# A change to a kernel

A Trainium2 kernel in raw Bass. Each change is traced through the code before it is run; then its result is given, and at the end why.

## The inputs

From the reference program:

~~~python
D_MODEL = 1024
BATCH = 1
SEQ = 512
DEPTH = 1
DILATED_GROUPS = ((128, 1), (512, 4), (2048, 16))
N_ATT_GROUPS = 3
ATT_HEADS_PER_GROUP = 4
ATT_HEAD_DIM = 128
ATT_WIDTH = N_ATT_GROUPS * ATT_HEADS_PER_GROUP * ATT_HEAD_DIM
ATT_OUT_WIDTH = ATT_HEADS_PER_GROUP * ATT_HEAD_DIM
ATT_Q_BLOCK = 128
ROPE_THETA = 500000.0
ROPE_DIMS = ATT_HEAD_DIM // 4
MLSTM_HEADS = 4
MLSTM_WIDTH = D_MODEL
MLSTM_HEAD_DIM = MLSTM_WIDTH // MLSTM_HEADS
MLSTM_CHUNK = 64
CONV_WIDTH = 4
D_FF = ((8 * D_MODEL // 3 + 127) // 128) * 128
RMS_EPS = 1e-6
COL_SIZES = (ATT_WIDTH, ATT_WIDTH, ATT_WIDTH, 2 * MLSTM_WIDTH, MLSTM_WIDTH, MLSTM_WIDTH,
             MLSTM_HEADS, MLSTM_HEADS, D_MODEL, D_MODEL)
IN_WIDTH = 3 * ATT_WIDTH + 4 * MLSTM_WIDTH + 2 * MLSTM_HEADS + 2 * D_MODEL
DEPTH_2 = 2
N_MIXERS = 2
N_HEADS = 16
HEAD_DIM = 64
N_KV_HEADS = 4
GROUP = N_HEADS // N_KV_HEADS
IDX_HEADS = 8
IDX_DIM = 64
TOPK_MAX = 256
Q_BLOCK = 128
ROPE_THETA_2 = 10000.0
CONV_WIDTH_2 = 3
def setup_inputs(seed=0):
    out = dict(first_inputs(seed))
    for name, value in second_inputs(seed + 1).items():
        if name != "x":
            out[name + "_2"] = value
    return out
def setup_inputs(seed=0):
    import zlib
    import numpy as np
    out = dict(_drawn_inputs(seed))
    spreads = {}
    factors = {'conv_b': 8.0,
     'mlstm_i_bias': 64.0,
     'ffn2_post_g': 3.201,
     'norm1_g_2': 6.359,
     'norm2_g_2': 8.0,
     'attn_q_norm_g_2': 8.0,
     'attn_k_norm_g_2': 8.0,
     'idx_k_ln_g_2': 8.0,
     'idx_k_ln_b_2': 8.0}
    for name, (base, spread) in spreads.items():
        noise = np.random.default_rng([zlib.crc32(name.encode()), seed]).standard_normal(out[name].shape)
        drawn = base * np.exp(spread * noise) if base else spread * noise
        out[name] = __import__('jax').numpy.asarray(drawn.astype(out[name].dtype))
    for name, factor in factors.items():
        out[name] = (out[name] * factor).astype(out[name].dtype)
    return out
~~~

## The kernel

This version passes the check below. Parts that the changes do not touch are left out, as marked.

~~~python
from contextlib import ExitStack
import numpy as np
import concourse.bass as bass
from concourse import mybir
F32 = mybir.dt.float32
F32R = mybir.dt.float32r
I32 = mybir.dt.int32
ALU = mybir.AluOpType
ACT = mybir.ActivationFunctionType
AX = mybir.AxisListType
P = 128
T = 512
D = 1024
DK = D // P
FF = 2816
FK = FF // P
EPS = 1e-6
NEG = -3.0e38
MASKED = -1.0e30
NRAW = 4
NSPL = 3
INV_2PI = 0.15915494309189535
PI_A = 6.28125
PI_B = 1.9350051879882812e-03
PI_C = 3.0199157663446332e-07
PI = 3.141592653589793
ROUND = 12582912.0
SIN_MAX = 3.1415925
C_ID, C_ONE, C_EPS, C_INVF, C_LOW, C_TRI, C_B64, C_R1, C_R2, C_SEL = (
    0, 128, 256, 257, 260, 388, 516, 644, 676, 804)
C_N = 1316
# ... lines 32 to 57 left out
    ang = (np.arange(T, dtype=np.float32)[None, :] * f1[np.arange(32) % 16][:, None]).astype(np.float32)
    cs = np.concatenate([np.cos(ang), np.sin(ang)], axis=1).astype(np.float32)
    return c, cs, fm
class Ring:
    def __init__(self, aps):
        self.aps, self.free, self.n = list(aps), [None] * len(aps), 0
    def take(self):
        i = self.n % len(self.aps)
        self.n += 1
        return i, self.aps[i], self.free[i]
class Queues:
    def __init__(self, sems):
        self.sems = sems
        self.ops = {e: [] for e in ("pe", "act", "dve", "pool", "sp")}
        self.count = {s: 0 for s in sems}
        self.seen = {e: {} for e in self.ops}
    def put(self, eng, fn, a, k, w, sem, step):
        q, seen = self.ops[eng], self.seen[eng]
        for t in w:
            if t is not None and seen.get(t[0], 0) < t[1]:
                seen[t[0]] = t[1]
                q.append(("wait", self.sems[t[0]], t[1]))
        if sem is None:
            q.append(("op", fn, a, k, None, 0))
            return None
        self.count[sem] += step
        q.append(("op", fn, a, k, self.sems[sem], step))
        return (sem, self.count[sem])
    def now(self):
        return [(s, self.count[s]) for s in ("pe", "act", "dve", "pool")]
    def run(self, eng, e):
        for op in self.ops[eng]:
            if op[0] == "wait":
                e.wait_ge(op[1], op[2])
            else:
                ins = op[1](*op[2], **op[3])
                if op[4] is not None:
                    ins.then_inc(op[4], op[5])
class Split:
    def __init__(self, hi, lo):
        self.hi, self.lo, self.tok, self.hi_tok = hi, lo, {}, {}
def program(nc, q, mem, A, out, cst, cs_tab, fm_tab, plan):
    chunks = []
    V, S, G, PE, SP = nc.vector, nc.scalar, nc.gpsimd, nc.tensor, nc.sync
    def dve(fn, *a, w=(), **k):
        return q.put("dve", fn, a, k, w, "dve", 1)
    def act(fn, *a, w=(), **k):
        return q.put("act", fn, a, k, w, "act", 1)
    def pool(fn, *a, w=(), **k):
        return q.put("pool", fn, a, k, w, "pool", 1)
    def mm(o, l, r, start, stop, w=(), done=False):
        return q.put("pe", PE.matmul, (o, l, r), dict(start=start, stop=stop), w, "pe" if done else None, 1)
    def tr(o, i, ident, w=(), done=False):
        return q.put("pe", PE.transpose, (o, i, ident), {}, w, "pe" if done else None, 1)
    def load(o, i, sem, w=(), eng="sp"):
        fn = SP.dma_start if eng == "sp" else G.dma_start
        return q.put(eng, fn, (o, i), {}, w, sem, 16)
    C = mem["C"]
    ident, ones = C[:, C_ID:C_ID + P], C[:, C_ONE:C_ONE + P]
    eps = C[:, C_EPS:C_EPS + 1]
    X, HH, HL, F16 = mem["X"], mem["HH"], mem["HL"], mem["F16"]
    TS = mem["TS"]
    PS = mem["PS"]
    VT, MOD, SM = mem["VT"], mem["MOD"], mem["SM"]
    bfree = [None] * 8
    def bank(b):
        return PS[:, b, :]
    st = dict(use=0, dma=0, spl=0, hold=False, pool=False)
    raw_tok, spl_tok, pe_done = {}, {}, {}
    RAW, WH, WL = mem["RAW"], mem["WH"], mem["WL"]
    def issue_dma(j):
        pieces, nk = plan[j]
        r = j % NRAW
        for c0, ap in pieces:
            n = ap.shape[1]
            tok = load(RAW[:, r, 0:nk, c0:c0 + n], ap.rearrange("(k p) n -> p k n", p=P), f"raw{r}",
                       w=[spl_tok.get(j - NRAW)])
        raw_tok[j] = tok
    def issue_split(j):
        pieces, nk = plan[j]
        r, s = j % NRAW, j % NSPL
        wd = max(c0 + ap.shape[1] for c0, ap in pieces)
        prev = pe_done.get(j - NSPL)
        t = act(S.activation, WH[:, s, 0:nk, 0:wd], RAW[:, r, 0:nk, 0:wd], ACT.Copy, w=[raw_tok[j], prev])
        e, fn = (pool, G.tensor_tensor) if st["pool"] else (dve, V.tensor_tensor)
        spl_tok[j] = e(fn, WL[:, s, 0:nk, 0:wd], RAW[:, r, 0:nk, 0:wd],
                         WH[:, s, 0:nk, 0:wd].bitcast(F32), ALU.subtract, w=[t, raw_tok[j], prev])
# ... lines 145 to 157 left out
    def use(pieces, nk):
        i = st["use"]
        st["use"] += 1
        chunks.append((pieces, nk))
        if plan is None:
            return i, WH[:, 0], WL[:, 0], None
        advance(i)
        s = i % NSPL
        return i, WH[:, s], WL[:, s], spl_tok[i]
    def wslice(w, r0, nk, c0, n):
        return [(0, w[r0:r0 + nk * P, c0:c0 + n])]
    background = []
    def pump():
        for g in list(background):
            try:
                next(g)
            except StopIteration:
                background.remove(g)
    def drain():
        while background:
            pump()
    busy = [False] * 8
    def grab(pool_):
        while True:
            for b in pool_:
                if not busy[b]:
                    busy[b] = True
                    pool_.remove(b)
                    pool_.append(b)
                    return b
            yield
    def release(b, t):
        bfree[b] = t
        busy[b] = False
    def fm(pieces, nk, x, kt0, b, first=True, last=True, n=P):
        i, wh, wl, wt = use(pieces, nk)
        o = PS[0:n, b, :]
        for k in range(nk):
            kk = kt0 + k
            w = [wt, x.tok.get(kk)] + ([bfree[b]] if first and k == 0 else [])
            end = last and k == nk - 1
            mm(o, wh[:, k, 0:n], x.hi[:, kk, :], first and k == 0, False, w=w)
            mm(o, wh[:, k, 0:n], x.lo[:, kk, :], False, False)
            t = mm(o, wl[:, k, 0:n], x.hi[:, kk, :], False, end, done=k == nk - 1)
            if k == nk - 1:
                pe_done[i] = t
            if k % 2:
                pump()
        ada_step()
        return t
    def fm_head(chs, x, each=None, after=None):
        used = [use(pieces, DK) for pieces, _ in chs]
        for k in range(DK):
            if each:
                each(k)
            for (_, b), (i, wh, wl, wt) in zip(chs, used):
                w = [wt, x.hi_tok.get(k)] + ([bfree[b]] if k == 0 else [])
                mm(bank(b), wh[:, k, :], x.hi[:, k, :], k == 0, False, w=w)
                mm(bank(b), wl[:, k, :], x.hi[:, k, :], False, False)
            toks = []
            for (_, b), (i, wh, wl, wt) in zip(chs, used):
                t = mm(bank(b), wh[:, k, :], x.lo[:, k, :], False, k == DK - 1, w=[x.tok.get(k)], done=k == DK - 1)
                toks.append(t)
                if k == DK - 1:
                    pe_done[i] = t
            if after:
                after(k)
        for _ in chs:
            ada_step()
        if plan is not None:
            advance(st["use"])
        return toks
    def tm(pieces, x, b, n, c0=0):
        i, wh, wl, wt = use(pieces, DK)
        for tb in range(4):
            o = PS[:, b, tb * n:(tb + 1) * n]
            ts = slice(tb * P, (tb + 1) * P)
            for k in range(DK):
                w = [wt, x.tok[k]] + ([bfree[b]] if tb == 0 and k == 0 else [])
                mm(o, x.hi[:, k, ts], wh[:, k, c0:c0 + n], k == 0, False, w=w)
                mm(o, x.lo[:, k, ts], wh[:, k, c0:c0 + n], False, False)
                t = mm(o, x.hi[:, k, ts], wl[:, k, c0:c0 + n], False, k == DK - 1, done=tb == 3 and k == DK - 1)
        pe_done[i] = t
        return t
    XR, VS = mem["XR"], mem["VS"]
    def rows(ap):
        if len(ap.shape) == 2:
            return ap.rearrange("a (r c) -> (a r) c", c=P)
        return ap.rearrange("a j (r c) -> (a j r) c", c=P)
# ... lines 247 to 254 left out
    col, n_all, sizes, t_vs = {}, 0, [], [None] * 4
    def load_stage(g, eng):
        nonlocal n_all
        r = 0
# ... lines 259 to 269 left out
    t_c = load(C[:, 0:C_LOW], cst[:, 0:C_LOW], "c")
# ... lines 271 to 274 left out
    IB, FB = mem["IB"], mem["FB"]
# ... lines 276 to 278 left out
    def vec(name, k=0):
        c = col[name] + k
        return VT[:, c:c + 1]
# ... lines 282 to 285 left out
    CA, ADA, ASUM = mem["CA"], mem["ADA"], mem["ASUM"]
    ada = dict(n=0, sum=None, read=None, ca=None, mod=None)
    ada_in, ada_done = {}, {}
    def ada_load(m):
        if m < 192:
            c, k = (m // 8) % 12, m % 8
            ada_in[m] = load(ADA[:, m % 2, :], A["ada_w_2"][m // 96][k * P:(k + 1) * P, c * 512:(c + 1) * 512],
                             f"ada{m % 2}", w=[ada_done.get(m - 2)])
    def ada_step():
# ... lines 295 to 307 left out
        if m < 192:
# ... lines 309 to 312 left out
            else:
                src = ADA[:, m % 2, :]
                t = pool(G.tensor_scalar, src, src, CA[:, k:k + 1], None, ALU.mult, w=w)
                t = pool(G.tensor_tensor, ASUM[:, :], ASUM[:, :], src, ALU.add, w=[t])
            ada["sum"] = ada_done[m] = t
            ada_load(m + 2)
        ada["n"] += 1
    for m in range(2):
        ada_load(m)
    sq = Ring([TS[:, 4, :], TS[:, 5, :]])
    nt = Ring([TS[:, i, :] for i in range(4)])
    acc, diag, RC = TS[:, 6, :], TS[:, 7, :], mem["RC"]
    ss = dict(tok=None, n=0, free=None, pre=None, rc=None)
    x_tok = [None] * DK
    RB, CB = 4, 5
    def sqrt_table():
        ss["pre"] = act(S.activation, RC[:, 4:5], eps, ACT.Sqrt, w=[t_c, ss["pre"]])
    def sumsq(src, w):
        if ss["n"] == 0:
            t0 = act(S.activation, acc, src, ACT.Square, w=list(w) + [ss["free"]])
            ss["tok"] = t0
            sqrt_table()
        else:
            i, ap, fr = sq.take()
            t0 = act(S.activation, ap, src, ACT.Square, w=list(w) + [fr])
            if ss["n"] == DK - 1:
                ss["last"] = i, ap, t0
            else:
                ss["tok"] = sq.free[i] = dve(V.tensor_tensor, acc, acc, ap, ALU.add, w=[t0, ss["tok"]])
        ss["n"] += 1
        return t0
    def column_sums(src, first, last, w):
        for tb in range(4):
            t = q.put("pe", PE.matmul, (PS[:, CB, tb:tb + 1], src[:, tb * P:(tb + 1) * P], ones[:, 0:1]),
                      dict(start=first and tb == 0, stop=last, skip_group_check=True),
                      list(w) + ([bfree[CB]] if first else []), "pe" if tb == 3 else None, 1)
        return t
    def rstd_rows():
        if ss["n"]:
            i, ap, t = ss["last"]
            column_sums(acc, True, False, [ss["tok"], t_c])
            t = column_sums(ap, False, True, [t])
            ss["free"], ss["n"] = t, 0
            sq.free[i] = t
        else:
            t = ss["sums"]
        t = act(S.activation, RC[:, 0:4], PS[:, CB, 0:4], ACT.Sqrt, bias=eps, scale=1.0 / D, w=[t, ss["rc"]])
        bfree[CB] = t
        t = dve(V.reciprocal, RC[:, 0:4], RC[:, 0:4], w=[t])
        w = [t] + q.now()
        for tb in range(4):
            t = dve(V.tensor_scalar, diag[:, tb * P:(tb + 1) * P], ident, RC[:, tb:tb + 1], None, ALU.mult, w=w)
        ss["rc"] = t
        if plan is not None and st["use"] < len(plan):
            advance(st["use"])
        return t
    def rstd_bank(t):
        return mm(bank(RB), ones, diag, True, True, w=[t, bfree[RB]], done=True)
    def finish_rstd():
        return rstd_bank(rstd_rows())
    H = Split(HH, HL)
    def normed(t_r, gain, shift=None, t_g=None):
        def each(k):
            i, ap, fr = nt.take()
            t = dve(V.scalar_tensor_tensor, ap, X[:, k, :], gain(k), bank(RB), ALU.mult, ALU.mult, w=[t_r, t_g, x_tok[k], fr])
            bfree[RB] = t
            if shift is None:
                t2 = act(S.activation, HH[:, k, :], ap, ACT.Copy, w=[t])
            else:
                t2 = act(S.activation, HH[:, k, :], ap, ACT.Identity, bias=shift(k), w=[t])
            H.hi_tok[k] = t2
            hi = HH[:, k, :].bitcast(F32)
            if k % 2:
                if shift is not None:
                    t2 = act(S.activation, ap, ap, ACT.Identity, bias=shift(k), w=[t2])
                t3 = pool(G.tensor_tensor, HL[:, k, :], ap, hi, ALU.subtract, w=[t2, t])
            elif shift is None:
                t3 = dve(V.tensor_tensor, HL[:, k, :], ap, hi, ALU.subtract, w=[t2, t])
            else:
                t3 = dve(V.scalar_tensor_tensor, HL[:, k, :], ap, shift(k), hi, ALU.add, ALU.subtract, w=[t2, t])
            nt.free[i] = t3
            H.tok[k] = t3
        return each
    def scaled(k, src, w, gain):
        t = H.hi_tok[k] = act(S.activation, HH[:, k, :], src, ACT.Copy, scale=gain(k), w=w)
        t = H.tok[k] = dve(V.scalar_tensor_tensor, HL[:, k, :], src, gain(k), HH[:, k, :].bitcast(F32),
                           ALU.mult, ALU.subtract, w=[t] + list(w))
        return t
    def split_to(x, k, src, w, cols=slice(0, T)):
        hi, lo = x.hi[:, k, cols], x.lo[:, k, cols]
        t = act(S.activation, hi, src, ACT.Copy, w=w)
        t = dve(V.tensor_tensor, lo, src, hi.bitcast(F32), ALU.subtract, w=[t] + list(w))
        x.tok[k] = t
        return t
    HG = mem["HG"]
    def turn_vectors(g):
        c0, n = sizes[g]
        t = tr(PS[:, 7, c0:c0 + n], VS[0:n, g, :], C[0:n, C_ID:C_ID + n], w=[t_vs[g], t_c, bfree[7]], done=True)
        bfree[7] = dve(V.tensor_copy, VT[:, c0:c0 + n], PS[:, 7, c0:c0 + n], w=[t])
        return bfree[7]
    def turn_x(k):
        b = 1 + k % 4
        for tb in range(4):
            t = tr(PS[:, b, tb * P:(tb + 1) * P], XR[:, tb, k * P:(k + 1) * P], ident,
                   w=[t_x, t_c, bfree[b]], done=tb == 3)
        x_tok[k] = t
    t_v = turn_vectors(0)
    ada["ca"] = act(S.activation, CA[:, :], VT[:, col["c_2"]:col["c_2"] + 8], ACT.Silu, w=[t_v])
    for k in range(4):
        turn_x(k)
    sqrt_table()
    if plan is not None:
        issue_split(0)
        st["spl"] = 1
    def first_tile(k):
        if k == 4 and plan is not None:
            st["hold"] = False
            advance(0)
        b = 1 + k % 4
        t = scaled(k, bank(b), [x_tok[k], t_v], lambda j: vec("ffn1_pre_g", j))
        t = x_tok[k] = dve(V.tensor_copy, X[:, k, :], bank(b), w=[x_tok[k]])
        bfree[b] = t
    def first_sums(k):
        square_sum(k)
        if k < 4:
            turn_x(k + 4)
    def square_sum(k):
        i, ap, fr = sq.take()
        t = act(S.activation, ap, X[:, k, :], ACT.Square, w=[x_tok[k], fr])
        ss["sums"] = sq.free[i] = column_sums(ap, k == 0, k == DK - 1, [t])
    U = Split(mem["UH"], mem["UL"])
    silu_r = Ring([TS[:, 0, :], TS[:, 1, :]])
    prod_r = Ring([TS[:, 2, :], TS[:, 3, :]])
    RS = TS[:, 8, :]
    def ffn_up(wg, wu, each, after=None, heads=2, scale=False, between=None):
        t = {}
        before = q.now()
        order = [(n, w) for n in range(FK) for w in range(2)]
        def chunk(n, w):
            return wslice((wg, wu)[w], 0, DK, n * P, P), (2 * n) % 4 + w
        for key, tok in zip(order, fm_head([chunk(*o) for o in order[:heads]], H, each, after)):
            t[key] = tok
        if scale:
            tr_ = rstd_rows()
            for n, w in order[heads:4]:
                c, b = chunk(n, w)
                t[n, w] = fm(c, DK, H, 0, b)
            tr_ = rstd_bank(tr_)
            t_rs = bfree[RB] = act(S.activation, RS, bank(RB), ACT.Copy, w=[tr_] + before)
        for i in range(2):
            silu_r.free[i], prod_r.free[i] = nt.free[i], nt.free[2 + i]
        for n in range(FK):
            for w in range(2):
                if (n, w) not in t:
                    c, b = chunk(n, w)
                    t[n, w] = fm(c, DK, H, 0, b)
            bg, bu = (2 * n) % 4, (2 * n) % 4 + 1
            i, s_ap, fr = silu_r.take()
            if scale:
                ts_ = bfree[bg] = dve(V.tensor_tensor, s_ap, bank(bg), RS, ALU.mult, w=[t[n, 0], fr, t_rs] + before)
                ts_ = act(S.activation, s_ap, s_ap, ACT.Silu, w=[ts_])
            else:
                ts_ = bfree[bg] = act(S.activation, s_ap, bank(bg), ACT.Silu, w=[t[n, 0], fr] + before)
            j, p_ap, fr = prod_r.take()
            if scale:
                tp = bfree[bu] = dve(V.tensor_tensor, p_ap, RS, bank(bu), ALU.mult, w=[t[n, 1], fr, t_rs])
                tp = dve(V.tensor_tensor, p_ap, p_ap, s_ap, ALU.mult, w=[ts_, tp])
            else:
                tp = bfree[bu] = dve(V.tensor_tensor, p_ap, s_ap, bank(bu), ALU.mult, w=[ts_, t[n, 1], fr])
            silu_r.free[i] = tp
            prod_r.free[j] = split_to(U, n, p_ap, [tp])
            if between and n == 3:
                between()
        for i in range(2):
            nt.free[i], nt.free[2 + i] = silu_r.free[i], prod_r.free[i]
    def ffn_down(wd, n, b):
        for c, nk in ((0, 8), (8, 8), (16, 6)):
            t = fm(wslice(wd, c * P, nk, n * P, P), nk, U, c, b, first=c == 0, last=c == 16)
        return t
    def keep_f(n, b, t, gain):
        t0 = act(S.activation, F16[:, n, :], bank(b), ACT.Copy, scale=gain(n), w=[t] + gk["hg"])
        bfree[b] = sumsq(bank(b), [t, t0])
    def residual_tile(t_r, k):
        i, ap, fr = nt.take()
        t = dve(V.tensor_tensor, ap, F16[:, k, :], bank(RB), ALU.mult, w=[t_r, fr])
        bfree[RB] = t
        e, fn = (pool, G.tensor_tensor) if k % 2 else (dve, V.tensor_tensor)
        nt.free[i] = x_tok[k] = e(fn, X[:, k, :], X[:, k, :], ap, ALU.add, w=[t])
    def ffn_first(each, after, heads, wg, wu, wd, post, between=None):
        ffn_up(wg, wu, each, after, heads, True, between)
        for n in range(DK):
            keep_f(n, n % 4, ffn_down(wd, n, n % 4), lambda k: HG[:, post + k:post + k + 1])
    def later_vectors():
        for g in range(1, 4):
            t = turn_vectors(g)
        gk["hg"] = []
        for j, name in enumerate(("ffn1_post_g", "ffn2_post_g")):
            gk["hg"].append(dve(V.tensor_scalar, HG[:, 8 * j:8 * j + 8], VT[:, col[name]:col[name] + 8], 0.5, None,
                                ALU.mult, w=[t]))
    gk = {}
    ffn_first(first_tile, first_sums, 1, A["ffn1_w_gate"][0], A["ffn1_w_up"][0], A["ffn1_w_down"][0], 0, later_vectors)
    t_r = finish_rstd()
    for k in range(DK):
        residual_tile(t_r, k)
        square_sum(k)
    t_r = finish_rstd()
    CS1, FMT = mem["CS1"], mem["FMT"]
    before = q.now()
    t_cs = load(CS1[0:32, :], cs_tab, "cs", w=before, eng="pool")
    t_fm = load(FMT[:, :], fm_tab, "fm", w=before, eng="pool")
    w_in = A["w_in"][0]
    SETS = mem["SETS"]
    set_free = [[], []]
    AT, ML, MG = Split(mem["ATH"], mem["ATL"]), Split(mem["MLH"], mem["MLL"]), Split(mem["MGH"], mem["MGL"])
    lb = Ring([0, 1])
    def lbank():
        return lb.take()[1]
    XB = [5, 6]
    def gates():
        ig, xf, nz, lf, cb = (TS[0:4, i, :] for i in range(5))
        t_ig = dve(V.tensor_scalar, ig, PS[0:4, gk["bi"], :], IB[:, 0:1], None, ALU.add, w=[gk["ti"], t_ib] + before)
        bfree[gk["bi"]] = t_ig
        t = dve(V.tensor_scalar, xf, PS[0:4, gk["bf"], :], FB[:, 0:1], None, ALU.add, w=[gk["tf"], t_ib])
        bfree[gk["bf"]] = t
        t1 = act(S.activation, nz, xf, ACT.Abs, w=[t])
        t1 = act(S.activation, nz, nz, ACT.Exp, scale=-1.0, w=[t1])
        t1 = act(S.activation, nz, nz, ACT.Ln, bias=C[0:4, C_ONE:C_ONE + 1], w=[t1])
# ... lines 540 to 542 left out
        t_av = dve(V.tensor_tensor, ig, ig, cb, ALU.subtract, w=[t, t_ig])
        gk["mx"] = dve(V.tensor_tensor_scan, MX, ig, ig, 0.0, ALU.max, ALU.max, w=[t_av])
        t = dve(V.tensor_tensor, EM, cb, MX, ALU.add, w=[gk["mx"]])
        gk["em"] = act(S.activation, EM, EM, ACT.Exp, scale=-1.0, w=[t])
        for _ in range(8):
            yield
# ... lines 549 to 551 left out
                   w=[t_av, bfree[b]], done=sb == 3)
        t = dve(V.tensor_copy, AVT[:, :], PS[:, b, 0:16], w=[t])
        release(b, t)
        gk["avt"] = t
    MX, EM = TS[0:4, 7, :], TS[0:4, 8, :]
    AVT = mem["AVT"]
    gk["bi"], gk["bf"] = lbank(), lbank()
    gk["ti"], gk["tf"] = fm_head(
        [(wslice(w_in, 0, DK, 8704, P), gk["bi"]), (wslice(w_in, 0, DK, 8708, P), gk["bf"])],
        H, normed(t_r, lambda k: vec("mix_pre_g", k)))
    for e in ("pe", "act", "dve", "pool"):
        q.ops[e].append(("wait", q.sems["c2"], t_c2[1]))
    background.append(gates())
    pump()
    nt.free[0:4] = [None] * 4
    rope_t = Ring([TS[:, 5, :], TS[:, 6, :]])
    def rope_first(dst, t, tok, key):
        x = yield from grab(XB)
        t2 = mm(PS[0:32, x, :], C[0:32, C_R1:C_R1 + 32], dst[0:32, :], True, True, w=[t, bfree[x]], done=True)
        i, ap, fr = rope_t.take()
        t3 = dve(V.tensor_tensor, ap[0:32, :], PS[0:32, x, :], CS1[0:32, T:2 * T], ALU.mult, w=[t2, fr, t_cs] + before)
        release(x, t3)
        t4 = dve(V.tensor_tensor, dst[0:32, :], dst[0:32, :], CS1[0:32, 0:T], ALU.mult, w=[t, t2])
        t4 = dve(V.tensor_tensor, dst[0:32, :], dst[0:32, :], ap[0:32, :], ALU.add, w=[t4, t3])
        rope_t.free[i] = t4
        tok[key] = [t, t4]
    def to_tokens(dst, t, tok, key):
        b = yield from grab(XB)
        for tb in range(4):
            t2 = tr(PS[:, b, tb * P:(tb + 1) * P], dst[:, tb * P:(tb + 1) * P], ident, w=[t, bfree[b]], done=tb == 3)
        t2 = act(S.activation, dst, bank(b), ACT.Copy, w=[t2])
        release(b, t2)
        tok[key] = [t2]
    def att_project(hd, s, tok):
        free = set_free[s]
        for g in range(3):
            for which, base in ((0, 0), (1, 1536), (2, 3072)):
                key = 2 * g + which if which < 2 else 6 + g
                dst = SETS[:, s, key, :]
                b = lbank()
                t = fm(wslice(w_in, 0, DK, base + (4 * g + hd) * P, P), DK, H, 0, b)
                t = act(S.activation, dst, bank(b), ACT.Copy, w=[t] + free)
                bfree[b] = t
                background.append((rope_first if which < 2 else to_tokens)(dst, t, tok, key))
    sm_n = [0]
    def small():
        c = sm_n[0] % 32
        sm_n[0] += 1
        return SM[:, 2 * c:2 * c + 1]
    pt_r = Ring([TS[:, 3, :], TS[:, 4, :]])
    att = dict(s_free=[bfree[2], bfree[3], bfree[4]], p_free=None)
    SCALE = float(P) ** -0.5
    def attention(hd, s, tok):
# ... lines 605 to 607 left out
        for tb in range(4):
            W = (tb + 1) * P
# ... lines 610 to 648 left out
        free = set_free[s]
# ... lines 650 to 734 left out
        for _ in range(3):
# ... lines 736 to 746 left out
    tok = None
    for n in range(8):
        todo, tok = tok, {}
# ... lines 750 to 756 left out
    before = q.now()
    gate_r = Ring([SETS[:, 0, 8, :], CS1[:, 0:T], CS1[:, T:2 * T]])
    t1_tok = []
    def gated_branch(n, gc, w, x, nk, b):
        t = fm(wslice(w_in, 0, DK, gc + n * P, P), DK, H, 0, b)
        i, ap, fr = gate_r.take()
        t = act(S.activation, ap, bank(b), ACT.Sigmoid, w=[t, fr] + before)
        bfree[b] = t
        b2 = lbank()
        t2 = fm(wslice(w, 0, nk, n * P, P), nk, x, 0, b2)
        return i, ap, t, b2, t2
    for n in range(DK):
        i, ap, t, b2, t2 = gated_branch(n, 8712, wa, AT, 4, lbank())
        t = dve(V.tensor_tensor, T1[:, n, :], ap, bank(b2), ALU.mult, w=[t, t2] + set_free[0] + before)
        gate_r.free[i] = bfree[b2] = t
        t1_tok.append(t)
    drain()
    before = q.now()
    gate_r = Ring([TS[:, i, :] for i in range(4)])
    for n in range(DK):
        i, ap, t, b2, t2 = gated_branch(n, 9736, wm, ML, 8, lbank())
        t = dve(V.tensor_tensor, ap, ap, bank(b2), ALU.mult, w=[t, t2])
        bfree[b2] = t
        t = dve(V.tensor_tensor, ap, ap, T1[:, n, :], ALU.add, w=[t, t1_tok[n]])
        gate_r.free[i] = split_to(MG, n, ap, [t] + before)
    w_out = A["w_out"][0]
    for n in range(DK):
        keep_f(n, n % 4, fm(wslice(w_out, 0, DK, n * P, P), DK, MG, 0, n % 4), lambda k: vec("mix_post_g", k))
    nt.free[0:4] = gate_r.free
    t_r = finish_rstd()
    sqrt_table()
    def second_tile(k):
        residual_tile(t_r, k)
        scaled(k, X[:, k, :], [x_tok[k]], lambda j: vec("ffn2_pre_g", j))
    ffn_first(second_tile, square_sum, 2, A["ffn2_w_gate"][0], A["ffn2_w_up"][0], A["ffn2_w_down"][0], 8)
    t_r = finish_rstd()
    for k in range(DK):
        residual_tile(t_r, k)
        square_sum(k)
    def mods(l, j, t):
        o = 96 + 16 * l + 8 * j
        sh, gt = 48 * l + 24 * j, 48 * l + 24 * j + 16
        g0 = col[("norm1_g_2", "norm2_g_2")[j]] + 8 * l
        t = dve(V.scalar_tensor_tensor, MOD[:, o:o + 8], MOD[:, sh + 8:sh + 16], 1.0, VT[:, g0:g0 + 8],
                ALU.add, ALU.mult, w=[t])
        return (t, lambda k: MOD[:, o + k:o + k + 1], lambda k: MOD[:, sh + k:sh + k + 1],
                lambda k: MOD[:, gt + k:gt + k + 1])
    while ada["n"] <= 192:
        ada_step()
    t_mod = ada["mod"]
    t_g, gain, shift, gate = mods(0, 0, t_mod)
    POSI = mem["POSI"]
    t_pos = load(POSI[:, :], A["positions_2"][0:1, :].to_broadcast([P, T]), "pos", w=q.now(), eng="pool")
    t_r = finish_rstd()
    w_att = A["attn_w_in_2"][0]
    head_banks = [lbank(), lbank()]
    head_toks = fm_head(list(zip([[(0, w_att[:, 2048:2112]), (64, w_att[:, 2048:2112])],
                                  wslice(w_att, 0, DK, 1536, P)], head_banks)),
                        H, normed(t_r, gain, shift, t_g))
    CS2 = mem["CS2"]
    before = q.now()
    pf, ang, kr, tmp = (TS[:, i, :] for i in range(4))
    cosT, sinT = CS2[:, 0, :], CS2[:, 1, :]
    t = dve(V.tensor_copy, pf, POSI[:, :], w=[t_pos] + before)
    t_pf = t
    t = dve(V.tensor_scalar, ang, pf, C[:, C_INVF:C_INVF + 1], None, ALU.mult, w=[t])
    t = dve(V.tensor_scalar, kr, ang, INV_2PI, ROUND, ALU.mult, ALU.add, w=[t])
    t = dve(V.tensor_scalar, kr, kr, ROUND, None, ALU.subtract, w=[t])
    for p in (PI_A, PI_B, PI_C):
        t = dve(V.scalar_tensor_tensor, ang, kr, -p, ang, ALU.mult, ALU.add, w=[t])
    t1 = dve(V.tensor_scalar, sinT, ang, SIN_MAX, -SIN_MAX, ALU.min, ALU.max, w=[t])
    t2 = dve(V.tensor_scalar, ang, ang, PI / 2, None, ALU.add, w=[t1])
    t2 = dve(V.tensor_scalar, tmp, ang, PI, -2.0 * PI, ALU.is_gt, ALU.mult, w=[t2])
    t2 = dve(V.tensor_tensor, ang, ang, tmp, ALU.add, w=[t2])
    t2 = dve(V.tensor_scalar, cosT, ang, SIN_MAX, -SIN_MAX, ALU.min, ALU.max, w=[t2])
    t1 = act(S.activation, sinT, sinT, ACT.Sin, w=[t1, t2])
    t_cs2 = act(S.activation, cosT, cosT, ACT.Sin, w=[t2])
    nt.free[0:4] = [t2] * 4
    QT, KD, VV, QI, KI = mem["QT"], mem["KD"], mem["VV"], mem["QI"], mem["KI"]
    MASK, WI, SCW = mem["MASK"], mem["WI"], mem["SCW"]
    O = Split(mem["OH"], mem["OL"])
    B64 = C[:, C_B64:C_B64 + P]
    before = q.now()
    xr = Ring([TS[:, 0, :], TS[:, 1, :], ADA[:, 0, :], ADA[:, 1, :]])
    s2r = Ring([TS[:, 2, :], TS[:, 7, :], ASUM[:, :]])
    rr = Ring([TS[:, 3, :], TS[:, 4, :]])
    t_ki, t_qi, t_q, t_k, t_vv = {}, {}, {}, {}, {}
    def rope(x_ap, i, t_x_, dst, toks, key):
        b = yield from grab(XB)
        t = mm(bank(b), C[:, C_R2:C_R2 + P], x_ap, True, True, w=[t_x_, bfree[b]], done=True)
        j, ap, fr = rr.take()
        t2 = dve(V.tensor_tensor, ap, bank(b), sinT, ALU.mult, w=[t, fr, t_cs2])
        release(b, t2)
        t3 = dve(V.tensor_tensor, dst, x_ap, cosT, ALU.mult, w=[t, t_x_, t_cs2] + before)
        t3 = dve(V.tensor_tensor, dst, dst, ap, ALU.add, w=[t3, t2])
        rr.free[j] = xr.free[i] = t3
        xr_busy[i] = False
        toks[key] = t3
    xr_busy = [False] * 4
    def take_x():
        while xr_busy[xr.n % 4]:
            pump()
        i, x, fr = xr.take()
        xr_busy[i] = True
        return i, x, fr
    def project(c0, scale=1.0, head=None):
        if head is None:
            b = lbank()
            t = fm(wslice(w_att, 0, DK, c0, P), DK, H, 0, b)
        else:
            b, t = head_banks[head], head_toks[head]
        i, x, fr = take_x()
        t2 = act(S.activation, x, bank(b), ACT.Copy, scale=scale, w=[t, fr] + before)
        bfree[b] = t2
        return i, x, b, t, t2
    def index_key(i, x, t):
        xbk = yield from grab(XB)
        t2 = mm(bank(xbk), B64, x, True, True, w=[t, bfree[xbk]], done=True)
        t = dve(V.scalar_tensor_tensor, x, bank(xbk), -1.0 / 64.0, x, ALU.mult, ALU.add, w=[t2, t])
        release(xbk, t)
        j, s2, fr = s2r.take()
        t2 = act(S.activation, s2, x, ACT.Square, w=[t, fr] + before)
        yield
        xbk = yield from grab(XB)
        t2 = mm(bank(xbk), B64, s2, True, True, w=[t2, bfree[xbk]], done=True)
        t2 = act(S.activation, s2, bank(xbk), ACT.Sqrt, bias=eps, scale=1.0 / 64.0, w=[t2])
        release(xbk, t2)
        t2 = dve(V.reciprocal, s2, s2, w=[t2])
        t = dve(V.tensor_tensor, x, x, s2, ALU.mult, w=[t, t2])
        s2r.free[j] = t
        t = dve(V.tensor_scalar, x, x, vec("idx_k_ln_g_2"), vec("idx_k_ln_b_2"), ALU.mult, ALU.add, w=[t])
        for _ in range(5):
            yield
        yield from rope(x, i, t, KI[:, :], t_ki, 0)
    st["pool"] = True
    i, x, b, _, t = project(2048, head=0)
    background.append(index_key(i, x, t))
    for c in range(4):
        i, x, b, _, t = project(1536 + c * P, head=1 if c == 0 else None)
        background.append(rope(x, i, t, QI[:, c, :], t_qi, c))
        if c == 1:
            b = lbank()
            t = tm(wslice(w_att, 0, DK, 2112, 8), H, b, 8)
            t_wi = dve(V.tensor_scalar, WI[:, :], PS[:, b, 0:32], float(8 ** -0.5 * 64 ** -0.5), None, ALU.mult, w=[t] + before)
            bfree[b] = t_wi
# ... lines 902 to 906 left out
    GT, EQ = TS[:, 8, :], SCW[:, 2, :]
    def indexer():
# ... lines 909 to 911 left out
        for tb in range(1, 4):
            W = (tb + 1) * P
# ... lines 914 to 950 left out
    ix = indexer()
    background.append(ix)
    def q_tile(c, i, x, t, j, s2, t2):
        for tb in range(4):
            o = tb * 16 + 2 * c
            t2 = mm(PS[:, 7, o:o + 2], s2[:, tb * P:(tb + 1) * P], B64[:, 0:P:64], True, True, w=[t2, bfree[7]], done=tb == 3)
        s2r.free[j] = t_rq[0] = t2
        yield from rope(x, i, t, QT[:, c, :], t_q, c)
    def k_tile(c, i, x, t, j, s2, t2):
        xbk = yield from grab(XB)
        t2 = mm(bank(xbk), B64, s2, True, True, w=[t2, bfree[xbk]], done=True)
        t2 = act(S.activation, s2, bank(xbk), ACT.Sqrt, bias=eps, scale=1.0 / 64.0, w=[t2])
        release(xbk, t2)
        t2 = dve(V.reciprocal, s2, s2, w=[t2])
        t = dve(V.tensor_tensor, x, x, s2, ALU.mult, w=[t, t2])
        s2r.free[j] = t
        for _ in range(5):
            yield
        kt, tk = mem["KT"][:, c, :], {}
        yield from rope(x, i, t, kt, tk, 0)
        for j in range(2):
            src = kt[64 * j:64 * j + 64, :]
            act(S.activation, KD[0:64, 2 * c + j, :], src, ACT.Copy, w=[tk[0]])
            t_k[2 * c + j] = act(S.activation, KD[64:128, 2 * c + j, :], src, ACT.Copy, w=[tk[0]])
    def v_tile(c, x, i, t):
        b = yield from grab(XB)
        for tb in range(4):
            t2 = tr(PS[:, b, tb * P:(tb + 1) * P], x[:, tb * P:(tb + 1) * P], ident, w=[t, bfree[b]], done=tb == 3)
        t2 = act(S.activation, VV[:, :, c * P:(c + 1) * P], bank(b).rearrange("p (t n) -> p t n", t=4), ACT.Copy, w=[t2] + before)
        release(b, t2)
        xr.free[i] = t2
        xr_busy[i] = False
        t_vv[c] = t2
    t_rq = [None]
    for c in range(2):
        i, x, b, t, t2 = project(1280 + c * P)
        background.append(v_tile(c, x, i, t2))
    for fn, n, c0, gname in ((k_tile, 2, 1024, "attn_k_norm_g_2"), (q_tile, 8, 0, "attn_q_norm_g_2")):
        for c in range(n):
            i, x, b, t, t2 = project(c0 + c * P, vec(gname))
            j, s2, fr = s2r.take()
            t3 = act(S.activation, s2, bank(b), ACT.Square, w=[t, t2, fr] + before)
            bfree[b] = t3
            background.append(fn(c, i, x, t2, j, s2, t3))
    while [g for g in background if g is not ix]:
        pump()
    st["pool"] = False
    RQ = mem["RQ"]
    t = act(S.activation, RQ[:, :], PS[:, 7, 0:64], ACT.Sqrt, bias=eps, scale=1.0 / 64.0, w=[t_rq[0]])
    bfree[7] = t
    t = dve(V.reciprocal, RQ[:, :], RQ[:, :], w=[t])
    t_rqs = dve(V.tensor_scalar, RQ[:, :], RQ[:, :], 0.125, None, ALU.mult, w=[t])
    pr_r = Ring([mem["F17"][:, i, :] for i in range(8)])
    PT = [F16[:, 4 * i:4 * i + 4, :].rearrange("p s (a b t) -> p s a b t", a=2, b=2) for i in range(2)]
    pt_free = [None, None]
    before = q.now()
    def probs(tb, g, i4):
        h = 4 * g + i4
        W = (tb + 1) * P
# ... lines 1010 to 1013 left out
        j, ap, fr = pr_r.take()
# ... lines 1015 to 1025 left out
    def turned(tb, g, i4, j, ap, t):
        b = xb2.take()[1]
        for sb in range(tb + 1):
            t2 = tr(PS[:, b, sb * P:(sb + 1) * P], ap[:, sb * P:(sb + 1) * P], ident, w=[t, bfree[b]], done=sb == tb)
        pr_r.free[j] = t2
        t2 = act(S.activation, PT[g % 2][:, 0:tb + 1, i4 % 2, i4 // 2, :],
                 PS[:, b, 0:(tb + 1) * P].rearrange("p (s t) -> p s t", t=P), ACT.Copy, w=[t2, pt_free[g % 2]] + before)
        bfree[b] = t2
        return t2
    def values(tb, g, t):
        for par in range(2):
            for sb in range(tb + 1):
                t2 = mm(PS[64 * par:64 * par + 64, 7, 0:256], VV[:, sb, g * 64:(g + 1) * 64],
                        PT[g % 2][:, sb, par, :, :].rearrange("p b t -> p (b t)"), sb == 0, sb == tb,
                        w=[t, t_vv[g // 2], bfree[7]], done=par == 1 and sb == tb)
        t = t2
        for i2 in range(2):
            t = split_to(O, 2 * g + i2, PS[:, 7, i2 * P:(i2 + 1) * P], [t2, t], cols=slice(tb * P, (tb + 1) * P))
        bfree[7] = t
        pt_free[g % 2] = t2
# ... lines 1046 to 1048 left out
    AHEAD, LATE = 5, 3
# ... lines 1050 to 1062 left out
    def gated(n, b, t, gate_):
        x_tok[n] = dve(V.scalar_tensor_tensor, X[:, n, :], bank(b), gate_(n), X[:, n, :], ALU.mult, ALU.add, w=[t, x_tok[n]])
        bfree[b] = x_tok[n]
        sumsq(X[:, n, :], [x_tok[n]])
# ... lines 1067 to 1069 left out
    def ffn_second(l):
        t_g, gain, shift, gate = mods(l, 1, t_mod)
        ffn_up(A["ffn_w_gate_2"][l], A["ffn_w_up_2"][l], normed(finish_rstd(), gain, shift, t_g))
        for n in range(DK):
            t = ffn_down(A["ffn_w_down_2"][l], n, n % 4)
            gated(n, n % 4, t, gate)
    ffn_second(0)
    t_g, gain, shift, gate = mods(1, 0, t_mod)
    t_r = finish_rstd()
    CV = Split(mem["CVH"], mem["CVL"])
    wc = A["conv_w_in_2"][0]
    def three(n):
        return [wslice(wc, 0, DK, j * D + n * P, P) for j in (1, 2, 0)]
    head_toks = fm_head(list(zip(three(0)[:2], (0, 1))), H, normed(t_r, gain, shift, t_g))
    head_toks.append(fm(three(0)[2], DK, H, 0, 2))
    before = q.now()
# ... lines 1086 to 1090 left out
        i, z, fr = zr.take()
# ... lines 1092 to 1095 left out
        j, y, fr = yr.take()
# ... lines 1097 to 1100 left out
        zr.free[i] = t
        t = dve(V.tensor_tensor, y, y, bank(bs[2]), ALU.mult, w=[t, tt[2]])
        bfree[bs[2]] = t
        yr.free[j] = split_to(CV, n, y, [t])
# ... lines 1105 to 1108 left out
    OUT = mem["OUT"]
    before = q.now()
    for tb in range(4):
# ... lines 1112 to 1118 left out
        t_out = load(out[0, tb * P:(tb + 1) * P, :], OUT[:, tb, :], "out", w=[t])
    q.ops["sp"].append(("wait", q.sems["out"], t_out[1]))
    return chunks
def build(nc, A, out, cst, cs_tab, fm_tab):
    with ExitStack() as ctx:
        base = 16512
        top = [base]
        def at(name, shape, dt, off):
            return nc.alloc_sbuf_tensor_at(name, shape, dt, offset=off)
        def new(name, shape, dt=F32):
            n = 4
            for s in shape[1:]:
                n *= s
            off = top[0]
            top[0] += (n + 31) // 32 * 32
            return at(name, shape, dt, off)
        mem = {}
# ... lines 1136 to 1143 left out
        mem["UL"] = new("UL", [P, FK, T], F32R)
        def over(name, shape, dt, off):
            mem[name] = at(name, shape, dt, uo + off)
        over("XR", [P, 4, D], F32, 0)
        over("VS", [P, 4, P], F32, 16384)
        over("ATH", [P, 4, T], F32R, 0)
        over("ATL", [P, 4, T], F32R, 8192)
        over("MLH", [P, 8, T], F32R, 16384)
        over("MLL", [P, 8, T], F32R, 32768)
        over("SETS", [P, 2, 9, T], F32, 49152)
        over("FMT", [P, 3 * T], F32, 16384)
        over("T1", [P, 8, T], F32, 49152)
        over("CS1", [P, 2 * T], F32, 86016)
        over("MGH", [P, 8, T], F32R, 49152)
        over("MGL", [P, 8, T], F32R, 65536)
        over("QT", [P, 8, T], F32, 0)
        over("KD", [P, 4, T], F32, 16384)
        over("VV", [P, 4, 256], F32, 24576)
        over("QI", [P, 4, T], F32, 28672)
        over("KI", [P, T], F32, 36864)
        over("MASK", [P, 4, T], F32, 38912)
        over("WI", [P, 32], F32, 47104)
        over("RQ", [P, 64], F32, 47232)
        over("OH", [P, 8, T], F32R, 51328)
        over("OL", [P, 8, T], F32R, 67712)
        over("KT", [P, 2, T], F32, 51328)
        over("SCW", [P, 3, T], F32, 55424)
        over("CS2", [P, 2, T], F32, 84096)
        over("POSI", [P, T], I32, 0)
        over("CVH", [P, 8, T], F32R, 0)
        over("CVL", [P, 8, T], F32R, 16384)
# ... lines 1175 to 1192 left out
        mem["PS"] = ctx.enter_context(nc.psum_tensor("PS", [P, 8, 512], F32))
        names = ["pe", "act", "dve", "pool", "c", "c2", "x", "vs0", "vs1", "vs2", "vs3", "ib", "cs", "fm", "pos", "out", "ada0", "ada1"] + [f"raw{i}" for i in range(NRAW)]
        sems = {n: ctx.enter_context(nc.semaphore(f"s_{n}")) for n in names}
# ... lines 1196 to 1200 left out
        def _(e):
            q.run("sp", e)
        @block.gpsimd
        def _(e):
            q.run("pool", e)
        @block.scalar
        def _(e):
            q.run("act", e)
        @block.vector
        def _(e):
            q.run("dve", e)
        @block.tensor
        def _(e):
            q.run("pe", e)
_INS = ['x', 'ffn1_pre_g', 'ffn1_w_gate', 'ffn1_w_up', 'ffn1_w_down', 'ffn1_post_g', 'mix_pre_g', 'w_in', 'conv_w',
# ... lines 1216 to 1220 left out
def kernel(**inputs):
# ... lines 1222 to 1225 left out
    for name in _INS:
        a = np.ascontiguousarray(inputs[name])
        arrays[f"in_{name}"] = a
        args[name] = nc.dram_tensor(f"in_{name}", a.shape, mybir.dt.from_np(a.dtype), kind="ExternalInput").ap()
    cst, cs_tab, fm_tab = constants()
    extra = []
    for name, a in (("const_tab", cst), ("const_rot", cs_tab), ("const_band", fm_tab)):
        arrays[name] = a
        extra.append(nc.dram_tensor(name, a.shape, F32, kind="ExternalInput").ap())
    out = nc.dram_tensor("out_x", (1, T, D), F32, kind="ExternalOutput").ap()
# ... lines 1236 to 1239 left out
~~~

## The check

Each version is built for the chip and then run in the instruction-level simulator with its race detector on. The run must end, and the outputs must be finite and agree with the reference within bounds. A version can fail by a data race, a semaphore race, a deadlock, NaN or inf, wrong values, a read of memory that it has not written, or a refusal by the build. The simulator fills memory that was never written with NaN and refuses most reads of bytes that still belong to an earlier tile. The race detector takes semaphore waits and drains, with what follows from them, as order. Queue order serves between TensorE's matmuls and transposes, except in the row-tile case below; on another engine it does not order a compute instruction's write after an earlier compute instruction's read, whatever the distance. It also counts as data races, when nothing orders them, two engines on one PSUM bank and 32-partition quadrant, reads included; two matmuls from different row tiles of one tiling mode into one bank and quadrant; and two Pool instructions in which different Q7 cores both read or both write the same 16 partitions, the cores being counted from each operand's start partition. A wait on an engine's compute instruction covers its earlier compute instructions. Most reads of SBUF or PSUM bytes last written under another tensor's name are refused, padding included.

## Change 1, to the kernel above

~~~diff
--- before.py
+++ after.py
@@ -327,7 +327,7 @@
     RB, CB = 4, 5
     def sqrt_table():
         ss["pre"] = act(S.activation, RC[:, 4:5], eps, ACT.Sqrt, w=[t_c, ss["pre"]])
-    def sumsq(src, w):
+    def sumsq(src, w, eng="dve"):
         if ss["n"] == 0:
             t0 = act(S.activation, acc, src, ACT.Square, w=list(w) + [ss["free"]])
             ss["tok"] = t0
@@ -338,7 +338,8 @@
             if ss["n"] == DK - 1:
                 ss["last"] = i, ap, t0
             else:
-                ss["tok"] = sq.free[i] = dve(V.tensor_tensor, acc, acc, ap, ALU.add, w=[t0, ss["tok"]])
+                e, fn = (pool, G.tensor_tensor) if eng == "pool" else (dve, V.tensor_tensor)
+                ss["tok"] = sq.free[i] = e(fn, acc, acc, ap, ALU.add, w=[t0, ss["tok"]])
         ss["n"] += 1
         return t0
     def column_sums(src, first, last, w):
@@ -348,14 +349,11 @@
                       list(w) + ([bfree[CB]] if first else []), "pe" if tb == 3 else None, 1)
         return t
     def rstd_rows():
-        if ss["n"]:
-            i, ap, t = ss["last"]
-            column_sums(acc, True, False, [ss["tok"], t_c])
-            t = column_sums(ap, False, True, [t])
-            ss["free"], ss["n"] = t, 0
-            sq.free[i] = t
-        else:
-            t = ss["sums"]
+        i, ap, t = ss["last"]
+        column_sums(acc, True, False, [ss["tok"], t_c])
+        t = column_sums(ap, False, True, [t])
+        ss["free"], ss["n"] = t, 0
+        sq.free[i] = t
         t = act(S.activation, RC[:, 0:4], PS[:, CB, 0:4], ACT.Sqrt, bias=eps, scale=1.0 / D, w=[t, ss["rc"]])
         bfree[CB] = t
         t = dve(V.reciprocal, RC[:, 0:4], RC[:, 0:4], w=[t])
@@ -420,7 +418,6 @@
     ada["ca"] = act(S.activation, CA[:, :], VT[:, col["c_2"]:col["c_2"] + 8], ACT.Silu, w=[t_v])
     for k in range(4):
         turn_x(k)
-    sqrt_table()
     if plan is not None:
         issue_split(0)
         st["spl"] = 1
@@ -433,13 +430,9 @@
         t = x_tok[k] = dve(V.tensor_copy, X[:, k, :], bank(b), w=[x_tok[k]])
         bfree[b] = t
     def first_sums(k):
-        square_sum(k)
+        sumsq(X[:, k, :], [x_tok[k]], "pool")
         if k < 4:
             turn_x(k + 4)
-    def square_sum(k):
-        i, ap, fr = sq.take()
-        t = act(S.activation, ap, X[:, k, :], ACT.Square, w=[x_tok[k], fr])
-        ss["sums"] = sq.free[i] = column_sums(ap, k == 0, k == DK - 1, [t])
     U = Split(mem["UH"], mem["UL"])
     silu_r = Ring([TS[:, 0, :], TS[:, 1, :]])
     prod_r = Ring([TS[:, 2, :], TS[:, 3, :]])
@@ -492,11 +485,11 @@
     def keep_f(n, b, t, gain):
         t0 = act(S.activation, F16[:, n, :], bank(b), ACT.Copy, scale=gain(n), w=[t] + gk["hg"])
         bfree[b] = sumsq(bank(b), [t, t0])
-    def residual_tile(t_r, k):
+    def residual_tile(t_r, k, on_pool):
         i, ap, fr = nt.take()
         t = dve(V.tensor_tensor, ap, F16[:, k, :], bank(RB), ALU.mult, w=[t_r, fr])
         bfree[RB] = t
-        e, fn = (pool, G.tensor_tensor) if k % 2 else (dve, V.tensor_tensor)
+        e, fn = (pool, G.tensor_tensor) if on_pool else (dve, V.tensor_tensor)
         nt.free[i] = x_tok[k] = e(fn, X[:, k, :], X[:, k, :], ap, ALU.add, w=[t])
     def ffn_first(each, after, heads, wg, wu, wd, post, between=None):
         ffn_up(wg, wu, each, after, heads, True, between)
@@ -513,8 +506,8 @@
     ffn_first(first_tile, first_sums, 1, A["ffn1_w_gate"][0], A["ffn1_w_up"][0], A["ffn1_w_down"][0], 0, later_vectors)
     t_r = finish_rstd()
     for k in range(DK):
-        residual_tile(t_r, k)
-        square_sum(k)
+        residual_tile(t_r, k, k % 3 > 0)
+        sumsq(X[:, k, :], [x_tok[k]])
     t_r = finish_rstd()
     CS1, FMT = mem["CS1"], mem["FMT"]
     before = q.now()
@@ -555,7 +548,7 @@
         gk["avt"] = t
     MX, EM = TS[0:4, 7, :], TS[0:4, 8, :]
     AVT = mem["AVT"]
-    gk["bi"], gk["bf"] = lbank(), lbank()
+    gk["bi"], gk["bf"] = 7, 2
     gk["ti"], gk["tf"] = fm_head(
         [(wslice(w_in, 0, DK, 8704, P), gk["bi"]), (wslice(w_in, 0, DK, 8708, P), gk["bf"])],
         H, normed(t_r, lambda k: vec("mix_pre_g", k)))
@@ -784,15 +777,14 @@
         keep_f(n, n % 4, fm(wslice(w_out, 0, DK, n * P, P), DK, MG, 0, n % 4), lambda k: vec("mix_post_g", k))
     nt.free[0:4] = gate_r.free
     t_r = finish_rstd()
-    sqrt_table()
     def second_tile(k):
-        residual_tile(t_r, k)
+        residual_tile(t_r, k, False)
         scaled(k, X[:, k, :], [x_tok[k]], lambda j: vec("ffn2_pre_g", j))
-    ffn_first(second_tile, square_sum, 2, A["ffn2_w_gate"][0], A["ffn2_w_up"][0], A["ffn2_w_down"][0], 8)
+    ffn_first(second_tile, lambda k: sumsq(X[:, k, :], [x_tok[k]], "pool"), 2, A["ffn2_w_gate"][0], A["ffn2_w_up"][0], A["ffn2_w_down"][0], 8)
     t_r = finish_rstd()
     for k in range(DK):
-        residual_tile(t_r, k)
-        square_sum(k)
+        residual_tile(t_r, k, k % 3 > 0)
+        sumsq(X[:, k, :], [x_tok[k]])
     def mods(l, j, t):
         o = 96 + 16 * l + 8 * j
         sh, gt = 48 * l + 24 * j, 48 * l + 24 * j + 16
@@ -813,25 +805,6 @@
     head_toks = fm_head(list(zip([[(0, w_att[:, 2048:2112]), (64, w_att[:, 2048:2112])],
                                   wslice(w_att, 0, DK, 1536, P)], head_banks)),
                         H, normed(t_r, gain, shift, t_g))
-    CS2 = mem["CS2"]
-    before = q.now()
-    pf, ang, kr, tmp = (TS[:, i, :] for i in range(4))
-    cosT, sinT = CS2[:, 0, :], CS2[:, 1, :]
-    t = dve(V.tensor_copy, pf, POSI[:, :], w=[t_pos] + before)
-    t_pf = t
-    t = dve(V.tensor_scalar, ang, pf, C[:, C_INVF:C_INVF + 1], None, ALU.mult, w=[t])
-    t = dve(V.tensor_scalar, kr, ang, INV_2PI, ROUND, ALU.mult, ALU.add, w=[t])
-    t = dve(V.tensor_scalar, kr, kr, ROUND, None, ALU.subtract, w=[t])
-    for p in (PI_A, PI_B, PI_C):
-        t = dve(V.scalar_tensor_tensor, ang, kr, -p, ang, ALU.mult, ALU.add, w=[t])
-    t1 = dve(V.tensor_scalar, sinT, ang, SIN_MAX, -SIN_MAX, ALU.min, ALU.max, w=[t])
-    t2 = dve(V.tensor_scalar, ang, ang, PI / 2, None, ALU.add, w=[t1])
-    t2 = dve(V.tensor_scalar, tmp, ang, PI, -2.0 * PI, ALU.is_gt, ALU.mult, w=[t2])
-    t2 = dve(V.tensor_tensor, ang, ang, tmp, ALU.add, w=[t2])
-    t2 = dve(V.tensor_scalar, cosT, ang, SIN_MAX, -SIN_MAX, ALU.min, ALU.max, w=[t2])
-    t1 = act(S.activation, sinT, sinT, ACT.Sin, w=[t1, t2])
-    t_cs2 = act(S.activation, cosT, cosT, ACT.Sin, w=[t2])
-    nt.free[0:4] = [t2] * 4
     QT, KD, VV, QI, KI = mem["QT"], mem["KD"], mem["VV"], mem["QI"], mem["KI"]
     MASK, WI, SCW = mem["MASK"], mem["WI"], mem["SCW"]
     O = Split(mem["OH"], mem["OL"])
@@ -847,7 +820,7 @@
         j, ap, fr = rr.take()
         t2 = dve(V.tensor_tensor, ap, bank(b), sinT, ALU.mult, w=[t, fr, t_cs2])
         release(b, t2)
-        t3 = dve(V.tensor_tensor, dst, x_ap, cosT, ALU.mult, w=[t, t_x_, t_cs2] + before)
+        t3 = pool(G.tensor_tensor, dst, x_ap, cosT, ALU.mult, w=[t, t_x_, t_cs2] + before)
         t3 = dve(V.tensor_tensor, dst, dst, ap, ALU.add, w=[t3, t2])
         rr.free[j] = xr.free[i] = t3
         xr_busy[i] = False
@@ -889,10 +862,29 @@
             yield
         yield from rope(x, i, t, KI[:, :], t_ki, 0)
     st["pool"] = True
-    i, x, b, _, t = project(2048, head=0)
-    background.append(index_key(i, x, t))
+    i, x, b, _, t_xi = project(2048, head=0)
+    first_qi = project(1536, head=1)
+    CS2 = mem["CS2"]
+    pf, ang, kr, tmp = (mem["CST"][:, i, :] for i in range(4))
+    cosT, sinT = CS2[:, 0, :], CS2[:, 1, :]
+    t = dve(V.tensor_copy, pf, POSI[:, :], w=[t_pos] + before)
+    t_pf = t
+    t = dve(V.tensor_scalar, ang, pf, C[:, C_INVF:C_INVF + 1], None, ALU.mult, w=[t])
+    t = dve(V.tensor_scalar, kr, ang, INV_2PI, ROUND, ALU.mult, ALU.add, w=[t])
+    t = dve(V.tensor_scalar, kr, kr, ROUND, None, ALU.subtract, w=[t])
+    for p in (PI_A, PI_B, PI_C):
+        t = dve(V.scalar_tensor_tensor, ang, kr, -p, ang, ALU.mult, ALU.add, w=[t])
+    t1 = dve(V.tensor_scalar, sinT, ang, SIN_MAX, -SIN_MAX, ALU.min, ALU.max, w=[t])
+    t2 = dve(V.tensor_scalar, ang, ang, PI / 2, None, ALU.add, w=[t1])
+    t2 = dve(V.tensor_scalar, tmp, ang, PI, -2.0 * PI, ALU.is_gt, ALU.mult, w=[t2])
+    t2 = dve(V.tensor_tensor, ang, ang, tmp, ALU.add, w=[t2])
+    t2 = dve(V.tensor_scalar, cosT, ang, SIN_MAX, -SIN_MAX, ALU.min, ALU.max, w=[t2])
+    t1 = act(S.activation, sinT, sinT, ACT.Sin, w=[t1, t2])
+    t_cs2 = act(S.activation, cosT, cosT, ACT.Sin, w=[t2])
+    before = q.now()
+    background.append(index_key(i, x, t_xi))
     for c in range(4):
-        i, x, b, _, t = project(1536 + c * P, head=1 if c == 0 else None)
+        i, x, b, _, t = project(1536 + c * P) if c else first_qi
         background.append(rope(x, i, t, QI[:, c, :], t_qi, c))
         if c == 1:
             b = lbank()
@@ -970,8 +962,8 @@
         yield from rope(x, i, t, kt, tk, 0)
         for j in range(2):
             src = kt[64 * j:64 * j + 64, :]
-            act(S.activation, KD[0:64, 2 * c + j, :], src, ACT.Copy, w=[tk[0]])
-            t_k[2 * c + j] = act(S.activation, KD[64:128, 2 * c + j, :], src, ACT.Copy, w=[tk[0]])
+            dve(V.tensor_copy, KD[0:64, 2 * c + j, :], src, w=[tk[0]])
+            t_k[2 * c + j] = dve(V.tensor_copy, KD[64:128, 2 * c + j, :], src, w=[tk[0]])
     def v_tile(c, x, i, t):
         b = yield from grab(XB)
         for tb in range(4):
@@ -992,8 +984,10 @@
             t3 = act(S.activation, s2, bank(b), ACT.Square, w=[t, t2, fr] + before)
             bfree[b] = t3
             background.append(fn(c, i, x, t2, j, s2, t3))
-    while [g for g in background if g is not ix]:
-        pump()
+    if ix in background:
+        background.remove(ix)
+    drain()
+    background.append(ix)
     st["pool"] = False
     RQ = mem["RQ"]
     t = act(S.activation, RQ[:, :], PS[:, 7, 0:64], ACT.Sqrt, bias=eps, scale=1.0 / 64.0, w=[t_rq[0]])
@@ -1156,6 +1150,7 @@
         over("CS1", [P, 2 * T], F32, 86016)
         over("MGH", [P, 8, T], F32R, 49152)
         over("MGL", [P, 8, T], F32R, 65536)
+        over("CST", [P, 4, T], F32, 67712)
         over("QT", [P, 8, T], F32, 0)
         over("KD", [P, 4, T], F32, 16384)
         over("VV", [P, 4, 256], F32, 24576)
~~~

### Trace

1. Hunks in order.
- `sumsq` gains `eng`; its add to `acc` (TS6) can go to Pool.
- `rstd_rows` always takes the `ss["last"]` path, bank CB=5.
- One `sqrt_table()` call is dropped (RC column 4).
- `first_sums` calls `sumsq(..., "pool")`; `square_sum` is deleted.
- `residual_tile` gains `on_pool`; callers pass `k % 3 > 0` or `False`.
- Gate banks become 7 and 2.
- A second `sqrt_table()` is dropped, and `sumsq` replaces `square_sum` in two more loops.
- The angle and sin/cos block moves after two `project` calls; its scratch moves from TS0..3 to `CST`, and `nt.free[0:4]` is no longer reset there.
- The cos product in `rope` goes to Pool.
- The KD copies go from ACT to DVE.
- The drain loop takes `ix` out first.
- `CST` is placed at 67712.

2. Does `sumsq` keep its count? First tile, k=0: `ss["n"]` is 0, so ACT squares into `acc` and `sqrt_table()` runs. k=1 takes TS4, k=2 TS5, k=3 TS4 again, waiting `fr`, the Pool add's token. k=7 stores `ss["last"]` and skips the add. n reaches 8, and `rstd_rows` sums `acc` and the last square, then sets n to 0. The residual loops likewise make eight calls after a `finish_rstd()`, so `ss["last"]` always exists.

3. Are the Pool adds ordered? Each waits `[t0, ss["tok"]]`: the ACT square and the previous add. At k=1 `tok` is the ACT write of `acc`. `column_sums(acc, ...)` waits the last Pool token. The next ACT write of `acc` waits `ss["free"]`, a PE token after both sums. All operands are SBUF and start at partition 0, so no two Q7 cores share partitions. Order holds.

4. Do the PSUM sums still work? With `start` true only for tb=0 of the first call, the bank's bits clear once. Columns 1..3 find clear bits and overwrite, and the second pass accumulates, which is the has_written rule on the Trainium skill's PSUM page. CB is guarded by `bfree[CB]`.

5. The dropped `sqrt_table()` calls write only RC column 4, while the printed users read RC 0:4. `ss["pre"]` starts as None and chains from the first `sumsq`. Harmless to values.

6. `residual_tile`: Pool now writes X for k=1,2,4,5,7. Could an earlier X[2] access be open? The add waits `t`, a DVE product that waits `t_r`. `t_r` is a PE matmul after the `diag` writes, which wait `q.now()`. ACT squares and DVE copies of X before that are covered. For `False` the DVE add follows from the same `t_r`. The square then waits `x_tok[k]`, and `nt.free[i]` is that same token.

7. Gate banks: `fm_head` writes 7 and 2 after `bfree[7]` (the DVE copy of the vectors) and `bfree[2]` (the `keep_f` square). `gates()` is pumped once before anything else; the printed start reads both banks on DVE and sets both `bfree` entries. `s_free=[bfree[2], ...]` is taken after that, so it carries the new token. Dropping two `lbank()` calls keeps the two-slot ring's parity.

8. Is bank 7 left open to an attention write? Rope results `tok[key] = [t, t4]` are DVE tokens later than both gate reads. Any PE score product fed by those tiles waits them, and a wait on a DVE compute instruction covers DVE's earlier compute instructions. The body of `attention` is left out, as is `mlstm`; the printed data flow into it supplies the order.

9. `CST` occupies 67712..75904 of the union: 4·512·4 = 8192 bytes. Its bytes overlap MGL (65536..81920), UL (from 45056) and OL (from 67712). `pf` is written with `before`, the `q.now()` taken after the head, so PE reads of UL and MGL are finished. KT ends at 55424, SCW at 61568, OH at 67712; CS2 starts at 84096. None touches it. `pf`, `ang`, `kr` and `tmp` are each written under the CST name before being read. OL is written later by DVE, behind an ACT token from a queue that waited a later `before`, so the CST reads are covered. The overs in the left-out part cannot be compared.

10. Moved block: is `t_cs2`, `sinT` or `before` used too early? Both early `project` calls use `head`, so `fm` and its `pump` do not run, and `xr_busy` is false. `index_key` is appended only after `t_cs2` exists. `i, x` still belong to slot 0, because `first_qi` is kept as a tuple, and its token is `t_xi`. At c=0 `first_qi` unpacks slot 1. TS0 and TS1 are written by ACT after the first `before`, which covers the Pool and DVE reads from `normed`.

11. POSI sits at 0..2048 under QT[:,0]. QT is written by Pool with `+ before`, and `before` was retaken after the block, so the DVE copy out of POSI is included. The Pool `rope` product waits `t, t_x_, t_cs2`; the DVE add waits `[t3, t2]`. The freed `x` carries the DVE token, which follows the Pool read. The first `rr` write to TS3 has no `before`, but its `t` is a PE product after an ACT copy that waited `before`. Closed.

12. `nt.free` is now stale after this phase. The next `nt.take` is in `normed` of `ffn_second`, whose product waits `t_r`, after `diag` waited `q.now()`. That covers xr, s2r and rr users of TS0..3.

13. KD copies on DVE: partitions 0..63 to 64..127 and the reverse, one SBUF input, 32-aligned starts, fp32. They wait `tk[0]`. `t_k` is the second copy's token and covers the first. OH later overwrites KT from ACT: OH tile 1 covers KT[:,1]. The ACT copy in `turned` carries `before`, taken after all copies were queued, ahead of the `split_to` writes on that queue.

14. Drain: can it spin at build time? `ix` is frozen while the others finish. If it holds one of banks 5 and 6, the other still serves, since each printed generator holds one bank at a time and releases it before yielding again. Only an indexer holding both across a yield would spin; its body is left out. If it has already finished it is appended again, and the next `next` raises StopIteration, which `pump` removes.

15. Deadlock otherwise: every wait names a token already counted when its instruction is queued, so added Pool work behind `ada_step` products makes no cycle.

16. No fault follows from the printed lines. The riskiest new access is the reuse of MGL/UL bytes by `CST`, closed by `w=[t_pos] + before`; next is bank 7, closed by the DVE tokens in `tok`. What remains is the unseen indexer's bank holding during the drain. The forecast is a pass.

Verdict before the run: it passes the check (chance of passing: 85 in 100).

### Result

The version passed the check.

## Why change 1 passed

A near version failed with a data race:

~~~text
RaceCondition: Serialization hazard (Pool instruction with Q7 core 0 reading SBUF partitions 64-79 then Pool instruction with Q7 core 4 reading SBUF partitions 64-79): the earlier instruction is Pool instruction #439 and engine Pool is only synchronized with Pool instructions through #435 when the current instruction issues; two Q7 cores both reading, or both writing, the same 16 SBUF partitions at the same time can corrupt data and hang the Pool engine (seen on trn2 hardware). Make the Pool engine wait for the earlier instruction's completion before it issues the current one.
Earlier instruction:
[cut]
~~~

From that version to this one:

~~~diff
--- before.py
+++ after.py
@@ -963,6 +963,6 @@
         for j in range(2):
             src = kt[64 * j:64 * j + 64, :]
-            pool(G.tensor_copy, KD[0:64, 2 * c + j, :], src, w=[tk[0]])
-            t_k[2 * c + j] = pool(G.tensor_copy, KD[64:128, 2 * c + j, :], src, w=[tk[0]])
+            dve(V.tensor_copy, KD[0:64, 2 * c + j, :], src, w=[tk[0]])
+            t_k[2 * c + j] = dve(V.tensor_copy, KD[64:128, 2 * c + j, :], src, w=[tk[0]])
     def v_tile(c, x, i, t):
         b = yield from grab(XB)
~~~

The easiest place to break is the KD duplication. For `j = 1`, `src = kt[64 * j:64 * j + 64, :]` starts at partition 64.

The near version issued it as `pool(G.tensor_copy, ...)`. By the settled rule, the Q7 cores of a Pool compute instruction are counted from the operand's start partition, so core 0 reads partitions 64-79. A full-height Pool operand starting at 0 has core 4 on those partitions. The message names exactly this: "Q7 core 0 reading SBUF partitions 64-79 then Pool instruction with Q7 core 4". Pool was synchronized only through #435, and the earlier instruction was #439.

The message's printed part names neither line. #439 is likely one of the two `j = 1` copies. The later one is likely a 128-partition Pool operation, such as the cos product in `rope` or the `WL` subtract while `st["pool"]` is true. The copies waited only `w=[tk[0]]`, and no printed wait holds the next Pool instruction for them.

Here both copies are `dve(V.tensor_copy, ...)`, so no Q7 core reads `kt` from partition 64. The printed Pool compute operands start at partition 0, including the new `acc` adds and cos products. The kernel before change 1 was protected by issuing these copies on ACT.

On a chip. No chip run of this version is shown, and a pass in the simulator leaves that open.

The trace in hindsight. The forecast was right. Step 13 decided the KD copies: it checked their engine, start partitions, `tk[0]` and `t_k`, and those facts hold. It did not say why Pool would fail there. Step 3 applied the Q7 test to the `acc` adds only, and step 11 covered the ordering of the Pool cos product without that test; its operands are full height from partition 0. Step 16 ranked `CST` and bank 7 as riskiest, and the near run shows a real fault in the copies instead.

One detail of step 8 is false: in `tok[key] = [t, t4]` only `t4` is a DVE token, while `t` is the ACT copy's. The order it argues for rests on `t4` and stands. Step 9's list of overlaps leaves out `SETS` (49152..86016), whose earlier accesses the same `before` covers. Steps 8, 9 and 14 lean on left-out bodies or placements. The pass settles, for the checker, step 14's doubt about the indexer's banks and step 9's about unseen overlays.

To carry over. When copies or arithmetic with half-height operands move between engines, count the Q7 cores from each Pool operand's start partition. Compare them with full-height Pool instructions, which need a wait or an explicit drain between them if different cores both read or both write the same 16 partitions.
